# Reordered opening phase: broadcast of the conditioning row, first RMSNorm by half sequence, keep-warm transposes, early projections, and a later slot for the output-weight factors

A Trainium2 kernel in Tile, reviewed for correctness before it was run.

## The reference

~~~python
import math
import jax, jax.numpy as jnp
from jax import lax
import numpy as np
D_MODEL = 1024
BATCH = 1
SEQ = 1024
DEPTH = 1
D_RNN = D_MODEL
RNN_HEADS = 8
RNN_BLOCK = D_RNN // RNN_HEADS
RNN_CONV = 4
RG_C = 8.0
ATT_HEADS = 8
HEAD_DIM = 128
ATT_WIDTH = ATT_HEADS * HEAD_DIM
Q_BLOCK = 128
D_FF = 3 * D_MODEL
FFN_CONV = 3
EPS = 1e-6
IN_SPLITS = (D_RNN, D_RNN, ATT_WIDTH, ATT_WIDTH, ATT_WIDTH, D_MODEL, D_MODEL)
D_IN = sum(IN_SPLITS)
kernel_name = "hybrid_rglru_stickbreak_adaln_convffn"
def rmsnorm(x, g):
    x32 = x.astype(jnp.float32)
    y = x32 * lax.rsqrt(jnp.mean(x32 * x32, axis=-1, keepdims=True) + EPS)
    return (y * g.astype(jnp.float32)).astype(x.dtype)
def causal_dwconv(x, w, b):
    k_w = w.shape[0]
    s = x.shape[1]
    xp = jnp.pad(x, ((0, 0), (k_w - 1, 0), (0, 0)))
    out = b + w[0] * xp[:, 0:s]
    for k in range(1, k_w):
        out = out + w[k] * xp[:, k:k + s]
    return out
def rg_lru(x, wa, ba, wx, bx, lam):
    b_, s_, c_ = x.shape
    xh = x.reshape(b_, s_, RNN_HEADS, RNN_BLOCK)
    r = jax.nn.sigmoid(jnp.einsum('bshi,hij->bshj', xh, wa).reshape(b_, s_, c_) + ba)
    i = jax.nn.sigmoid(jnp.einsum('bshi,hij->bshj', xh, wx).reshape(b_, s_, c_) + bx)
    log_a = -RG_C * r.astype(jnp.float32) * jax.nn.softplus(-lam.astype(jnp.float32))
    a = jnp.exp(log_a)
    mult = jnp.sqrt(-jnp.expm1(2.0 * log_a))
    u = mult * (i * x).astype(jnp.float32)
    def step(h, inp):
        a_t, u_t = inp
        h = a_t * h + u_t
        return h, h
    h0 = jnp.zeros((b_, c_), jnp.float32)
    _, hs = lax.scan(step, h0, (jnp.swapaxes(a, 0, 1), jnp.swapaxes(u, 0, 1)))
    return jnp.swapaxes(hs, 0, 1).astype(x.dtype)
def head_rmsnorm(x, g):
    return rmsnorm(x, g)
def stick_breaking_attention(q, k, v):
    b_, s_, h_, d_ = q.shape
    nb = s_ // Q_BLOCK
    scale = 1.0 / math.sqrt(d_)
    kh = jnp.transpose(k, (0, 2, 1, 3))
    vh = jnp.transpose(v, (0, 2, 1, 3))
    qb = jnp.transpose(q.reshape(b_, nb, Q_BLOCK, h_, d_), (1, 0, 3, 2, 4))
    key_pos = jnp.arange(s_)
    def one_block(args):
        q_blk, blk = args
        q_pos = blk * Q_BLOCK + jnp.arange(Q_BLOCK)
        mask = key_pos[None, :] < q_pos[:, None]
        z = jnp.einsum('bhqd,bhkd->bhqk', q_blk, kh).astype(jnp.float32) * scale
        log_beta = jax.nn.log_sigmoid(z)
        log_1mb = jnp.where(mask, log_beta - z, 0.0)
        suffix = lax.cumsum(log_1mb, axis=3, reverse=True) - log_1mb
        attn = jnp.where(mask, jnp.exp(log_beta + suffix), 0.0)
        return jnp.einsum('bhqk,bhkd->bhqd', attn.astype(v.dtype), vh)
    out = lax.map(one_block, (qb, jnp.arange(nb)))
    return jnp.transpose(out, (1, 0, 3, 2, 4)).reshape(b_, s_, h_ * d_)
def setup_inputs(seed: int = 0) -> dict:
    key = jax.random.key(seed)
    ks = jax.random.split(key, 24)
    n = jax.random.normal
    L, D = DEPTH, D_MODEL
    u = jax.random.uniform(ks[10], (L, D_RNN), minval=0.9, maxval=0.999)
    a0 = u ** (1.0 / RG_C)
    lam = jnp.log(a0) - jnp.log1p(-a0)
    return {
        "x": n(ks[0], (BATCH, SEQ, D), jnp.float32),
        "c": n(ks[1], (BATCH, D), jnp.float32),
        "ada_w": n(ks[2], (L, D, 6 * D), jnp.float32) * (0.5 * D ** -0.5),
        "ada_b": n(ks[3], (L, 6 * D), jnp.float32) * 0.01,
        "norm1_g": 1.0 + 0.05 * n(ks[4], (L, D), jnp.float32),
        "w_in": n(ks[5], (L, D, D_IN), jnp.float32) * D ** -0.5,
        "conv_w": n(ks[6], (L, RNN_CONV, D_RNN), jnp.float32) * RNN_CONV ** -0.5,
        "conv_b": n(ks[7], (L, D_RNN), jnp.float32) * 0.01,
        "rg_wa": n(ks[8], (L, RNN_HEADS, RNN_BLOCK, RNN_BLOCK), jnp.float32) * RNN_BLOCK ** -0.5,
        "rg_ba": n(ks[9], (L, D_RNN), jnp.float32) * 0.01,
        "rg_wx": n(ks[11], (L, RNN_HEADS, RNN_BLOCK, RNN_BLOCK), jnp.float32) * RNN_BLOCK ** -0.5,
        "rg_bx": n(ks[12], (L, D_RNN), jnp.float32) * 0.01,
        "rg_lambda": lam.astype(jnp.float32),
        "q_norm_g": 1.0 + 0.05 * n(ks[13], (L, HEAD_DIM), jnp.float32),
        "k_norm_g": 1.0 + 0.05 * n(ks[14], (L, HEAD_DIM), jnp.float32),
        "w_out": n(ks[15], (L, D, D), jnp.float32) * D ** -0.5,
        "norm2_g": 1.0 + 0.05 * n(ks[16], (L, D), jnp.float32),
        "ffn_up": n(ks[17], (L, D, 2 * D_FF), jnp.float32) * D ** -0.5,
        "ffn_conv_w": n(ks[18], (L, FFN_CONV, 2 * D_FF), jnp.float32) * FFN_CONV ** -0.5,
        "ffn_conv_b": n(ks[19], (L, 2 * D_FF), jnp.float32) * 0.01,
        "ffn_down": n(ks[20], (L, D_FF, D), jnp.float32) * D_FF ** -0.5,
    }
def reference(x, c, ada_w, ada_b, norm1_g, w_in, conv_w, conv_b, rg_wa, rg_ba, rg_wx, rg_bx,
              rg_lambda, q_norm_g, k_norm_g, w_out, norm2_g, ffn_up, ffn_conv_w, ffn_conv_b,
              ffn_down):
    b_, s_, d_ = x.shape
    cuts = np.cumsum(IN_SPLITS)[:-1].tolist()
    for l in range(DEPTH):
        mod = c @ ada_w[l] + ada_b[l]
        sh1, sc1, gt1, sh2, sc2, gt2 = [m[:, None, :] for m in jnp.split(mod, 6, axis=-1)]
        h = rmsnorm(x, norm1_g[l]) * (1.0 + sc1) + sh1
        p = h @ w_in[l]
        xr, yr, q, k, v, ga, gb = jnp.split(p, cuts, axis=-1)
        xr = causal_dwconv(xr, conv_w[l], conv_b[l])
        y_a = rg_lru(xr, rg_wa[l], rg_ba[l], rg_wx[l], rg_bx[l], rg_lambda[l]) * jax.nn.gelu(yr)
        q = head_rmsnorm(q.reshape(b_, s_, ATT_HEADS, HEAD_DIM), q_norm_g[l])
        k = head_rmsnorm(k.reshape(b_, s_, ATT_HEADS, HEAD_DIM), k_norm_g[l])
        v = v.reshape(b_, s_, ATT_HEADS, HEAD_DIM)
        y_b = stick_breaking_attention(q, k, v)
        mix = jax.nn.sigmoid(ga) * y_a + jax.nn.sigmoid(gb) * y_b
        x = x + gt1 * (mix @ w_out[l])
        h2 = rmsnorm(x, norm2_g[l]) * (1.0 + sc2) + sh2
        up = causal_dwconv(h2 @ ffn_up[l], ffn_conv_w[l], ffn_conv_b[l])
        g_ff, v_ff = jnp.split(up, 2, axis=-1)
        x = x + gt2 * ((jax.nn.gelu(g_ff) * v_ff) @ ffn_down[l])
    return x
_drawn_inputs = setup_inputs
def setup_inputs(seed=0):
    import zlib
    import numpy as np
    out = dict(_drawn_inputs(seed))
    spreads = {}
    factors = {'ada_b': 2.856,
     'conv_b': 5.451,
     'rg_ba': 64.0,
     'rg_bx': 25.317,
     'q_norm_g': 8.0,
     'k_norm_g': 8.0,
     'ffn_conv_b': 8.0}
    for name, (base, spread) in spreads.items():
        noise = np.random.default_rng([zlib.crc32(name.encode()), seed]).standard_normal(out[name].shape)
        drawn = base * np.exp(spread * noise) if base else spread * noise
        out[name] = __import__('jax').numpy.asarray(drawn.astype(out[name].dtype))
    for name, factor in factors.items():
        out[name] = (out[name] * factor).astype(out[name].dtype)
    return out
~~~

## The kernel before

This version passed the check below.

Parts that the change does not touch are left out, as marked.

~~~python
import math
from contextlib import ExitStack
import concourse.bass as bass
import concourse.tile as tile
from concourse import mybir
from concourse._compat import with_exitstack
from concourse.masks import make_identity
F32 = mybir.dt.float32
F32R = mybir.dt.float32r
I32 = mybir.dt.int32
BF16 = mybir.dt.bfloat16
AF = mybir.ActivationFunctionType
ALU = mybir.AluOpType
P = 128
S = 1024
D = 1024
NB = D // P
H2 = 512
HEADS = 8
DFF = 3072
NF = DFF // P
NK = NF // 2
EPS = 1e-6
RG_C = 8.0
COLS = [("g1", 8), ("cb", 8), ("ba", 8), ("bx", 8), ("lam", 8), ("g2", 8), ("gq", 1), ("gk", 1), ("cw", 32),
        ("ab", 48), ("fb", 48), ("fw", 144)]
BUFS = {"raw": 2, "wh": 4, "wl": 4, "pre": 4, "beta": 3, "sg": 4}
WHOLE = (5, 7)
AHEAD = 2000
@with_exitstack
def trunk(ctx, tc, x, x_t, c, cols, ada_t, w_in, rg_w, w_out, ffn_up, ffn_down, out):
# ... lines 32 to 38 left out
    cst = ctx.enter_context(tc.tile_pool(name="cst", bufs=1))
    A = ctx.enter_context(tc.tile_pool(name="A", bufs=32))
    B = ctx.enter_context(tc.tile_pool(name="B", bufs=8))
    W = ctx.enter_context(tc.tile_pool(name="W", bufs=2))
    def atile(name):
        return A.tile([P, H2], F32R, tag="a", name=name)
    def btile(name):
        return B.tile([P, S], F32, tag="b", name=name)
    def lo_of(out_, full, hi_):
        return tt(out=out_, in0=full, in1=hi_.bitcast(F32), op=ALU.subtract)
    ident = cst.tile([P, P], F32, name="ident")
    make_identity(nc, ident)
    sel = W.tile([P, 4, P], F32, tag="raw", name="sel").rearrange("p k m -> p (k m)")[:, :256].rearrange("p (a b) -> p a b", a=16)
    nc.gpsimd.memset(sel, 0.0)
    nc.gpsimd.affine_select(out=sel, in_=sel, compare_op=ALU.not_equal, fill=1.0, base=0,
                            pattern=[[1, 16], [-1, 16]], channel_multiplier=0)
    selr = cst.tile([P, 16, 16], F32R, name="selr")
    nc.vector.tensor_copy(selr, sel)
    par = cst.tile([P, sum(k for _, k in COLS)], F32, name="par")
    nc.sync.dma_start(par, cols)
    mod = cst.tile([P, 48], F32, name="mod")
    first, n0 = {}, 0
    for name, k in COLS:
        first[name] = n0
        n0 += k
    def col(name, j=0, k=1):
        return par[:, first[name] + j:first[name] + j + k]
    one = ExitStack()
    pp = one.enter_context(tc.tile_pool(name="m1p", bufs=1, space=bass.MemoryType.PSUM))
    cb = one.enter_context(tc.tile_pool(name="cb", bufs=1)).tile([P, D], F32, name="cb")
    gqs = cst.tile([P, 1], F32, name="gqs")
    def rsqrt(pool, src, p, n, scale, name):
        size = max(n, P) if pool is m1 else 4
        m, r, t = (pool.tile([P, size], F32, tag=f"rs_{k}", name=f"{name}{k}", bufs=1)[:p, :n] for k in "mrt")
        y = pool.tile([P, size], I32, tag="rs_y", name=name + "y", bufs=1)[:p, :n]
        tsc(out=m, in0=src, scalar1=scale, scalar2=EPS, op0=ALU.mult, op1=ALU.add)
        tsc(out=y, in0=m.bitcast(I32), scalar1=1, scalar2=None, op0=ALU.logical_shift_right)
        tsc(out=y, in0=y, scalar1=-1.0, scalar2=float(0x5F3759DF), op0=ALU.mult, op1=ALU.add)
        cur = y.bitcast(F32)
        for _ in range(3):
            stt(out=t, in0=cur, scalar=-0.5, in1=cur, op0=ALU.mult, op1=ALU.mult)
            tt(out=t, in0=t, in1=m, op=ALU.mult)
            stt(out=r, in0=t, scalar=1.5, in1=cur, op0=ALU.add, op1=ALU.mult)
            cur = r
        return r
    hi = [[None, None] for _ in range(NB)]
    lo = [[None, None] for _ in range(NB)]
    s1 = cst.tile([P, NB], F32, name="s1")
    s2 = cst.tile([P, NB], F32, name="s2")
    sp8 = cst.tile([P, NB], F32, name="sp8")
    nsp8 = cst.tile([P, NB], F32, name="nsp8")
    m1 = one.enter_context(tc.tile_pool(name="m1", bufs=1))
    def wsplit(w, j, n, name, ahead=AHEAD, lo_eng=None):
        kk = 4 // n
        parts = []
        with tc.high_priority(offset=ahead):
            for i in range(NB // kk):
                raw = W.tile([P, kk, n * P], F32, tag="raw", name=f"{name}r{i}", bufs=2)
                for b in range(n):
                    nc.sync.dma_start(raw[:, :, b * P:(b + 1) * P], w[j + b, :, kk * i:kk * i + kk, :])
                wh = W.tile([P, kk, n * P], F32R, tag="wh", name=f"{name}h{i}", bufs=4)
                wl = W.tile([P, kk, n * P], F32R, tag="wl", name=f"{name}l{i}", bufs=4)
                nc.scalar.copy(wh, raw)
                (lo_eng or nc.vector).tensor_tensor(out=wl, in0=raw, in1=wh.bitcast(F32), op=ALU.subtract)
                parts.append((wh, wl))
        return parts
    def dot(t, n):
        stt(out=t, in0=t, scalar=1.0, in1=cb, op0=ALU.mult, op1=ALU.mult, accum_out=mod[:, n:n + 1])
    def modulate(t, n):
        dot(t, n)
        tt(out=mod[:, n:n + 1], in0=mod[:, n:n + 1], in1=col("ab", n), op=ALU.add)
    def halves(t, hf):
        return t[:, hf * H2:(hf + 1) * H2]
    def gemm(acc, parts, hi, lo, hfs, ks=range(NB)):
        for k in ks:
            wh, wl = parts[k // 4]
            for i, (w, r) in enumerate(((wh, hi), (wh, lo), (wl, hi))):
                for hf in hfs:
                    mm(acc[hf], w[:, k % 4], r[k][hf], start=(k == 0 and i == 0), stop=(k == NB - 1 and i == 2))
    ab1 = cst.tile([P, NB], F32, name="ab1")
    nc.vector.tensor_scalar_add(ab1, col("ab", 8, 8), 1.0)
    ada_rows = ada_t.rearrange("(n p) k -> n p k", p=P)
    def load_modulation(j):
        if j % 4 < 2:
            both = m1.tile([P, 2, D], F32, tag=("vh", "vl")[j % 4], name=f"ada{j}")
            sc, sh = both[:, 0], both[:, 1]
        else:
            sc, sh = (m1.tile([P, D], F32, tag=tag, name=f"ada{n}", bufs=2) for tag, n in (("al", 8 + j), ("ah", j)))
        nc.sync.dma_start(sc, ada_rows[8 + j])
        nc.sync.dma_start(sh, ada_rows[j])
        return sc, sh
    def scale_shift(j, sc, sh):
        dot(sc, 8 + j)
        dot(sh, j)
        stt(out=s1[:, j:j + 1], in0=mod[:, 8 + j:9 + j], scalar=ab1[:, j:j + 1], in1=col("g1", j),
            op0=ALU.add, op1=ALU.mult)
        tt(out=mod[:, j:j + 1], in0=mod[:, j:j + 1], in1=col("ab", j), op=ALU.add)
    def first_load(comp, rtag):
        raws = []
        for i in range(2):
            raw = (W if rtag == "raw" else m1).tile([P, 4, P], F32, tag=rtag, name=f"w{comp}_0r{i}", bufs=BUFS[rtag])
            nc.sync.dma_start(raw, w_in[comp * NB, :, 4 * i:4 * i + 4, :])
            raws.append(raw)
        return raws
    def first_split(comp, raws, htag, ltag):
        parts = []
        for i, raw in enumerate(raws):
            wh = (W if htag == "wh" else m1).tile([P, 4, P], F32R, tag=htag, name=f"w{comp}_0h{i}", bufs=BUFS[htag])
            wl = (W if ltag == "wl" else m1).tile([P, 4, P], F32R, tag=ltag, name=f"w{comp}_0l{i}", bufs=BUFS[ltag])
            nc.scalar.copy(wh, raw)
            parts.append((wh, wl))
        return parts
    def first_rest(comp, raws):
        for (wh, wl), raw in zip(first_w[comp], raws):
            lo_of(wl, raw, wh)
    ss = cst.tile([P, NB], F32, name="ss")
    FIRST = ((3, "acc"), (2, "z"), (6, "tp"))
    with tc.manual_schedule():
        xr = [btile(f"xr{t}") for t in range(NB)]
        raws, ada = {}, {}
        nc.sync.dma_start(cb, c.broadcast_to((P, D)))
        ada = {0: load_modulation(0)}
        for t in range(NB):
            nc.sync.dma_start(xr[t], x[t * P:(t + 1) * P, :])
        raws = {3: first_load(3, "raw"), 2: first_load(2, "pre")}
        ada[1] = load_modulation(1)
        raws[6] = first_load(6, "pre")
        for j in range(2, 6):
            ada[j] = load_modulation(j)
        first_w, hn = {}, {}
        def squares(t):
            junk = m1.tile([P, D], F32, tag="y", name=f"junk1_{t}", bufs=2)
            act(junk, xr[t], AF.Square, accum_out=ss[:, t:t + 1])
        def weights(comp, htag, ltag):
            first_w[comp] = first_split(comp, raws[comp], htag, ltag)
            first_rest(comp, raws[comp])
        def norm(on_act):
            r = rsqrt(m1, ss, P, NB, 1.0 / D, "r1")
            for t in range(NB):
                if t in on_act:
                    act(xr[t], xr[t], AF.Identity, scale=r[:, t:t + 1])
                else:
                    tsc(out=xr[t], in0=xr[t], scalar1=r[:, t:t + 1], scalar2=None, op0=ALU.mult)
        def channels(n):
            j, hf = units[n]
            px = pp.tile([P, H2], F32, tag=("st", "py")[n % 2], name=f"px{j}_{hf}", bufs=1)
            for u in range(4):
                nc.tensor.transpose(px[:, u * P:(u + 1) * P], xr[4 * hf + u][:, j * P:(j + 1) * P], ident)
            hi[j][hf] = atile(f"hh{j}_{hf}")
            hn[n] = m1.tile([P, H2], F32, tag="prr", name=f"hn{j}_{hf}", bufs=4)
            for dst in (hi[j][hf], hn[n]):
                act(dst, px, AF.Identity, bias=mod[:, j:j + 1], scale=s1[:, j:j + 1])
        def rest(n):
            j, hf = units[n]
            lo[j][hf] = atile(f"hl{j}_{hf}")
            lo_of(lo[j][hf], hn.pop(n), hi[j][hf])
        units = [(j, hf) for j in range(NB) for hf in range(2)]
        first_acc = {comp: [pp.tile([P, H2], F32, tag=tag, name=f"acc{comp}_0_{hf}", bufs=2) for hf in range(2)]
                     for comp, tag in FIRST}
        scale_shift(0, *ada.pop(0))
        for t in range(NB):
            squares(t)
        first_w[3] = first_split(3, raws[3], "wh", "wl")
        norm((3, 4))
        first_rest(3, raws[3])
        for n in range(2):
            channels(n)
            rest(n)
        weights(2, "wh", "wl")
        for hf in range(2):
            gemm(first_acc[3], first_w[3], hi, lo, (hf,), (0,))
        scale_shift(1, *ada.pop(1))
        weights(6, "beta", "sg")
        for n, (j, hf) in enumerate(units):
            if n + 2 < len(units):
                channels(n + 2)
                rest(n + 2)
            for comp, _ in FIRST[n < 2:]:
                gemm(first_acc[comp], first_w[comp], hi, lo, (hf,), (j,))
            if n % 2 == 0 and n // 2 + 2 < NB:
                scale_shift(n // 2 + 2, *ada.pop(n // 2 + 2))
            elif n // 2 + 6 < NB:
                ada[n // 2 + 6] = load_modulation(n // 2 + 6)
    lam = col("lam", 0, 8)
    tu = cst.tile([P, NB], F32, name="tu")
    ts_ = cst.tile([P, NB], F32, name="ts_")
    tz = cst.tile([P, NB], F32, name="tz")
    act(tu, lam, AF.Abs)
    act(tu, tu, AF.Exp, scale=-1.0)
    nc.vector.tensor_scalar_add(ts_, tu, 2.0)
    nc.vector.reciprocal(ts_, ts_)
    tt(out=ts_, in0=ts_, in1=tu, op=ALU.mult)
    tt(out=tz, in0=ts_, in1=ts_, op=ALU.mult)
    nc.vector.memset(tu, 1.0 / 17)
    for m in (15, 13, 11, 9, 7, 5, 3, 1):
        tt(out=tu, in0=tu, in1=tz, op=ALU.mult)
        nc.vector.tensor_scalar_add(tu, tu, 1.0 / m)
    tt(out=tu, in0=tu, in1=ts_, op=ALU.mult)
    tsc(out=tz, in0=lam, scalar1=-1.0, scalar2=0.0, op0=ALU.mult, op1=ALU.max)
    stt(out=sp8, in0=tu, scalar=2.0, in1=tz, op0=ALU.mult, op1=ALU.add)
    nc.vector.tensor_scalar_mul(sp8, sp8, RG_C)
    nc.vector.tensor_scalar_mul(nsp8, sp8, -1.0)
    nc.vector.tensor_scalar_mul(gqs, col("gq"), 1.0 / math.sqrt(P))
    mix = []
    dram = ctx.enter_context(tc.tile_pool(name="dr", bufs=1, space=bass.MemoryType.DRAM))
    ybd = dram.tile([HEADS, P, S], F32, name="ybd")
    gts = dram.tile([2, D], F32, name="gts")
    rkd = dram.tile([HEADS, S], F32, name="rkd")
    x2d = dram.tile([NB, P, D], F32, name="x2d")
    yed = dram.tile([NF, P, S], F32, name="yed")
    td = dram.tile([NF, P, S], F32, name="td")
    wsd = dram.tile([8, NK, P, H2], F32, name="wsd")
    opd = dram.tile([8, NB // 2, P, 2, H2], F32, name="opd")
    def proj(comp, h, evac):
        parts = wsplit(w_in, comp * NB + h, 1, f"w{comp}_{h}") if h or comp not in first_acc else None
        for hf in range(2):
            if parts:
                acc = pp.tile([P, H2], F32, tag="acc", name=f"acc{comp}_{h}_{hf}", bufs=2)
                gemm({hf: acc}, parts, hi, lo, (hf,))
            else:
                acc = first_acc[comp][hf]
            with tc.high_priority(offset=AHEAD):
                evac(hf, acc)
    def pre(name):
        return m1.tile([P, H2], F32, tag="pre", name=name, bufs=4)
    def prr(name):
        return m1.tile([P, H2], F32R, tag="prr", name=name, bufs=4)
    def squares(st, base, hf, acc, nm):
        sh, sq, sl_ = prr(f"sh{nm}"), pre(f"sq{nm}"), prr(f"sl{nm}")
        act(sh, acc, AF.Square)
        act(sq, acc, AF.Square)
        lo_of(sl_, sq, sh)
        for s_ in (sh, sl_):
            for t in range(4):
                row = base + 4 * hf + t
                mm(st, selr[:, row], s_[:, t * P:(t + 1) * P], start=(row == 0 and s_ is sh),
                   stop=(row == 15 and s_ is sl_))
    def qk(h):
        st = pp.tile([P, H2], F32, tag="st", name=f"st{h}", bufs=1)[:16, :P]
        kg = [None, None]
        def evac_k(hf, acc):
            kg[hf] = pre(f"kg{h}_{hf}")
            act(kg[hf], acc, AF.Identity, scale=col("gk"))
            squares(st, 0, hf, acc, f"k{h}_{hf}")
        qh = B.tile([P, S], F32R, tag="b", name=f"qh{h}")
        ql = B.tile([P, S], F32R, tag="b", name=f"ql{h}")
        def evac_q(hf, acc):
            act(halves(qh, hf), acc, AF.Identity, scale=gqs)
            stt(out=halves(ql, hf), in0=acc, scalar=gqs, in1=halves(qh, hf).bitcast(F32),
                op0=ALU.mult, op1=ALU.subtract)
            squares(st, 8, hf, acc, f"q{h}_{hf}")
        proj(3, h, evac_k)
        proj(2, h, evac_q)
        with tc.high_priority(offset=AHEAD):
            r16 = rsqrt(m1, st, 16, P, 1.0 / P, f"r{h}")
            ptr = pp.tile([P, H2], F32, tag="st", name=f"rt{h}", bufs=1)[:, :16]
            nc.tensor.transpose(ptr, r16, ident[:16, :16])
            rkq = m1.tile([P, 24], F32, tag="rkq", name=f"rkq{h}", bufs=2)
            nc.vector.tensor_copy(rkq[:, 0:16], ptr)
            nc.vector.tensor_scalar_mul(rkq[:, 16:24], ptr[:, 8:16], -1.0)
            nc.sync.dma_start(rkd[h].rearrange("(t p) -> t p", p=P), r16[:NB])
            kh = B.tile([P, S], F32R, tag="b", name=f"kh{h}")
            kl = B.tile([P, S], F32R, tag="b", name=f"kl{h}")
            for hf in range(2):
                rb = m1.tile([P, H2], F32, tag="prr", name=f"rb{h}_{hf}", bufs=4)
                nc.sync.dma_start(rb, halves(rkd[h:h + 1], hf).broadcast_to((P, H2)))
                tt(out=kg[hf], in0=rb, in1=kg[hf], op=ALU.mult)
                nc.scalar.copy(halves(kh, hf), kg[hf])
                lo_of(halves(kl, hf), kg[hf], halves(kh, hf))
        return qh, ql, kh, kl, rkq
    def values(h):
        parts = wsplit(w_in, 4 * NB + h, 2, f"wv{h}")
        vh = m1.tile([P, NB, 2 * P], F32R, tag="vh", name=f"vh{h}")
        vl = m1.tile([P, NB, 2 * P], F32R, tag="vl", name=f"vl{h}")
        for tq in range(4):
            hf = tq // 2
            acc = pp.tile([P, H2], F32, tag="acc", name=f"accv{h}_{tq}", bufs=2)
            for k in range(NB):
                wh, wl = parts[k // 2]
                for t in range(2):
                    ts_ = slice((tq % 2 * 2 + t) * P, (tq % 2 * 2 + t + 1) * P)
                    for i, (r, w) in enumerate(((hi, wh), (hi, wl), (lo, wh))):
                        mm(acc[:, t * 2 * P:(t + 1) * 2 * P], r[k][hf][:, ts_], w[:, k % 2],
                           start=(k == 0 and i == 0 and t == 0),
                           stop=(k == NB - 1 and i == 2 and t == 1), skip_group_check=True)
            with tc.high_priority(offset=AHEAD):
                sl = slice(2 * tq, 2 * tq + 2)
                src = acc.rearrange("p (t d) -> p t d", t=2)
                nc.scalar.copy(vh[:, sl], src)
                lo_of(vl[:, sl], src, vh[:, sl])
        return vh, vl
    def attention(h, y, qh, ql, kh, kl, rkq, vt):
        vh, vl = vt
        d0 = (h % 2) * P
        for g in range(NB // 2):
            nslab = (2 * g + 5) // 4
            ah = [m1.tile([P, 4, 2, P], F32R, tag="ah", name=f"ah{h}_{g}_{i}", bufs=2) for i in range(nslab)]
            al = [m1.tile([P, 4, 2, P], F32R, tag="al", name=f"al{h}_{g}_{i}", bufs=2) for i in range(nslab)]
            for e in range(2):
# ... lines 338 to 341 left out
                for i in range((qb + 4) // 4 - 1, -1, -1):
# ... lines 343 to 345 left out
                    z = pp.tile([P, H2], F32, tag="z", name=f"z{h}_{qb}_{i}", bufs=2)
# ... lines 347 to 349 left out
                    beta = m1.tile([P, H2], F32, tag="beta", name=f"beta{h}_{qb}_{i}", bufs=3)
                    st = m1.tile([P, H2 + 1], F32, tag="st", name=f"stk{h}_{qb}_{i}", bufs=3)
# ... lines 352 to 368 left out
                    tp = pp.tile([P, H2], F32, tag="tp", name=f"tp{h}_{qb}_{i}", bufs=2)
# ... lines 370 to 374 left out
            ada = m1.tile([P, D], F32, tag="ada", name=f"ada{h}_{g}")
# ... lines 376 to 379 left out
            py = pp.tile([P, H2], F32, tag="py", name=f"py{h}_{g}", bufs=1)
# ... lines 381 to 388 left out
    def down_sums(slot):
        for q in range(48 * slot // 32, 48 * (slot + 1) // 32):
            k, i = divmod(q, 4)
            if i == 0:
                wds[k] = [m1.tile([P, H2], F32, tag="wd", name=f"wd{k}_{n}", bufs=4) for n in range(4)]
# ... lines 394 to 401 left out
    def gate_b(h):
        sg = []
        def evac_g(hf, acc):
            g = m1.tile([P, H2], F32, tag="sg", name=f"sg{h}_{hf}", bufs=4)
# ... lines 406 to 409 left out
    def gate_row(i):
        n = (16, 40)[i]
        ptr = pp.tile([P, H2], F32, tag="st", name=f"gt{i}p", bufs=1)[:NB, :P]
        nc.tensor.transpose(ptr, mod[:, n:n + 8], ident)
        row = m1.tile([P, P], F32, tag="rs_m", name=f"gt{i}r")[:NB]
        nc.vector.tensor_copy(row, ptr)
        nc.sync.dma_start(gts[i].rearrange("(t p) -> t p", p=P), row)
    for h in range(HEADS):
        y = m1.tile([P, S], F32, tag="y", name=f"yb{h}", bufs=2)
# ... lines 419 to 438 left out
    fps = banks.enter_context(tc.tile_pool(name="fps", bufs=2, space=bass.MemoryType.PSUM))
    def acc_tile(name):
        return fps.tile([P, S], F32, tag="acc", name=name, bufs=3)
    m3 = ctx.enter_context(tc.tile_pool(name="m3", bufs=2, side="right"))
    KO = NB // 2
    with ExitStack() as both:
        wo1 = both.enter_context(tc.tile_pool(name="wo1", bufs=1))
        gt1 = wo1.tile([P, D], F32, name="gt1", bufs=1)
        nc.sync.dma_start(gt1, gts[0:1].broadcast_to((P, D)))
        ob = {}
        def pair_tile(name):
            return wo1.tile([P, 2, H2], F32R, tag="op", name=name, bufs=6)
        def out_factors(k, step):
# ... lines 452 to 456 left out
            if step == 0:
                ob[k] = []
                for n, (kh_, nf) in enumerate(((0, 0), (0, 1), (1, 1), (1, 0))):
                    b = wo1.tile([P, H2], F32, tag=f"ob{n}", name=f"ob{n}_{k}", bufs=1)
                    r0 = (kh_ * KO + k) * P
                    nc.sync.dma_start(b, w_out[r0:r0 + P, nf * H2:(nf + 1) * H2])
                    ob[k].append(b)
                for n, b in enumerate(ob[k]):
                    tt(out=b, in0=b, in1=halves(gt1, n in (1, 2)), op=ALU.mult)
                for n, i in ((1, 0), (3, 2), (2, 3)):
                    keep_parts(n, ob[k][i])
            else:
                b = ob.pop(k)
                for n, dst, a, op, c_ in ((7, 2, 1, ALU.subtract, 2), (5, 1, 0, ALU.subtract, 1), (6, 0, 2, ALU.subtract, 0),
                                          (4, 3, 3, ALU.add, 0)):
                    tt(out=b[dst], in0=b[a], in1=b[c_], op=op)
                for n, i in ((7, 2), (5, 1), (6, 0), (4, 3)):
                    keep_parts(n, b[i])
        m2 = both.enter_context(tc.tile_pool(name="m2", bufs=2))
        def proj2(comp, h):
            parts = wsplit(w_in, comp * NB + h, 1, f"w{comp}_{h}")
            acc = acc_tile(f"acc{comp}_{h}")
            gemm([halves(acc, 0), halves(acc, 1)], parts, hi, lo, (0, 1))
            return acc
        def t2(tag, h, hf, dt=F32, bufs=2):
            return m2.tile([P, H2], dt, tag=tag, name=f"{tag}{h}_{hf}", bufs=bufs)
        order = [None]
        def act_next(*args, **kw):
            with tc.issue_after(order[0]) if order[0] is not None else ExitStack():
                order[0] = act(*args, **kw).ins
        def lru_head(h):
            acc = proj2(0, h)
            raw = m2.tile([P, 2, P], F32, tag="rg", name=f"rg{h}")
            nc.sync.dma_start(raw, rg_w[h])
            gh = m2.tile([P, 2, P], F32R, tag="rgh", name=f"rgh{h}")
            gl = m2.tile([P, 2, P], F32R, tag="rgl", name=f"rgl{h}")
            nc.scalar.copy(gh, raw)
            lo_of(gl, raw, gh)
            xcs = []
            with tc.high_priority(offset=AHEAD):
                for hf in range(2):
                    o = hf * H2
                    xc = t2("xc", h, hf)
                    act(xc, acc[:, o:o + H2], AF.Identity, bias=col("cb", h), scale=col("cw", 3 * NB + h))
                    for d in (1, 2, 3):
                        i0 = max(0, d - o)
                        stt(out=xc[:, i0:], in0=acc[:, o + i0 - d:o + H2 - d], scalar=col("cw", (3 - d) * NB + h),
                            in1=xc[:, i0:], op0=ALU.mult, op1=ALU.add)
                    xcs.append(xc)
            rs, is_ = [], []
            for hf in range(2):
                xh, xl = t2("xh", h, hf, F32R, 1), t2("xl", h, hf, F32R, 1)
                nc.scalar.copy(xh, xcs[hf])
                lo_of(xl, xcs[hf], xh)
                for i, (b, nm, lst) in enumerate((("ba", "r", rs), ("bx", "i", is_))):
                    pg = fps.tile([P, H2], F32, tag="px", name=f"pg{h}_{hf}_{b}", bufs=2)
                    mm(pg, gh[:, i], xh, start=True, stop=False)
                    mm(pg, gh[:, i], xl, start=False, stop=False)
                    mm(pg, gl[:, i], xh, start=False, stop=True)
                    dst = t2(nm, h, hf)
                    act_next(dst, pg, AF.Sigmoid, bias=col(b, h))
                    lst.append(dst)
            ths = []
            for hf in range(2):
                th = t2("th", h, hf)
                act_next(th, rs[hf], AF.Tanh, scale=sp8[:, h:h + 1])
                tt(out=is_[hf], in0=is_[hf], in1=xcs[hf], op=ALU.mult)
                ths.append(th)
            return rs, is_, ths
        def lru_tail(h, rs, is_, ths):
            as_, hs = [], []
            for hf in range(2):
                a, th = t2("aa", h, hf), ths[hf]
                act_next(a, rs[hf], AF.Exp, scale=nsp8[:, h:h + 1])
                act(rs[hf], a, AF.Square)
                stt(out=th, in0=rs[hf], scalar=1.0, in1=th, op0=ALU.add, op1=ALU.mult)
                as_.append(a)
            for hf in range(2):
                act_next(ths[hf], ths[hf], AF.Sqrt)
                tt(out=is_[hf], in0=is_[hf], in1=ths[hf], op=ALU.mult)
                y = t2("hs", h, hf)
                nc.vector.tensor_tensor_scan(out=y, data0=as_[hf], data1=is_[hf],
                                             initial=0.0 if hf == 0 else hs[0][:, H2 - 1:H2],
                                             op0=ALU.mult, op1=ALU.add)
                hs.append(y)
            return hs
        def gate(comp, h, func):
            acc = proj2(comp, h)
            gs = []
            for hf in range(2):
                gs.append(t2(f"gate{comp}", h, hf))
                with tc.high_priority(offset=AHEAD):
                    act_next(gs[hf], halves(acc, hf), func)
            return gs
        for h in range(HEADS):
            mix.append(btile(f"mix{h}"))
            nc.sync.dma_start(mix[h], ybd[h])
            out_factors(*divmod(h, 2))
            head = lru_head(h)
            gelu = gate(1, h, AF.Gelu_apprx_tanh)
            hs = lru_tail(h, *head)
            ga = gate(5, h, AF.Sigmoid) if h >= len(early_ga) else [halves(early_ga[h], hf) for hf in range(2)]
            for g in (gelu, ga):
                for hf in range(2):
                    tt(out=hs[hf], in0=hs[hf], in1=g[hf], op=ALU.mult)
            for hf in range(2):
                tt(out=halves(mix[h], hf), in0=halves(mix[h], hf), in1=hs[hf], op=ALU.add)
        banks.close()
        banks = ExitStack()
        fps = banks.enter_context(tc.tile_pool(name="fpb", bufs=2, space=bass.MemoryType.PSUM, reuse_waits="tile"))
        def bank(b, name):
            return fps.tile([P, H2], F32, tag=f"bk{b}", name=name, bufs=1)
# ... lines 569 to 577 left out
        bz = [bank(b, f"oz{b}") for b in (0, 1, 4, 5)]
        by = None
        def keep_tile(tag, n, name):
            return m2.tile([P, H2], F32, tag=tag, name=name, bufs=n)
        OUT = (1, 2, 6, 5, 3, 7, 4)
        osteps = [(n, k) for n in OUT for k in range(KO)]
        oleft, oright, xs = {}, {}, {}
        x1s = [W.tile([P, H2], F32, tag="wl", name=f"x1s{k}", bufs=4) for k in range(KO)]
        x2s = [keep_tile(tag, 2, f"x2s{k}") for k, tag in enumerate(("gate1", "gate1", "gate5", "gate5"))]
        def out_left(s_):
            n, k = osteps[s_]
            full = {1: halves(mix[k], 0), 2: halves(mix[KO + k], 0), 4: halves(mix[KO + k], 1), 5: x1s[k], 6: x2s[k],
                    3: x2s[k], 7: halves(mix[k], 1)}[n]
            if n == 4:
                both_ = B.tile([P, S], F32R, tag="b", name=f"o{s_}")
                oleft[s_] = halves(both_, 0), halves(both_, 1)
            else:
                oleft[s_] = atile(f"oh{s_}"), atile(f"ol{s_}")
            nc.scalar.copy(oleft[s_][0], full)
            lo_of(oleft[s_][1], full, oleft[s_][0])
        def out_right(s_):
            if s_ < len(osteps):
                oright[s_] = pair_tile(f"or{s_}")
                nc.sync.dma_start(oright[s_].bitcast(F32), opd[osteps[s_]])
        def out_mm(s_, t):
            n, k = osteps[s_]
            (lh, ll), r = oleft[s_], oright[s_]
            for i, (a, b) in enumerate(((lh, 0), (lh, 1), (ll, 0))):
                mm({2: bz, 7: by, 4: by}.get(n, bx)[t], a[:, t * P:(t + 1) * P], r[:, b],
                   start=(n in (1, 2, 7) and k == 0 and i == 0), stop=(n in (2, 3, 4) and k == KO - 1 and i == 2),
                   skip_group_check=True)
        def x_half(t, nf):
            if (t, nf) in xs:
# ... lines 611 to 617 left out
        ss2 = m3.tile([P, 2 * NB], F32, tag="ss2", name="ss2", bufs=1)
        def sum_done(t, nf):
            nc.sync.dma_start(x2d[t][:, nf * H2:(nf + 1) * H2], xs[t, nf])
            junk = m2.tile([P, D], BF16, tag="hs", name=f"junk2_{t}_{nf}")
            act(junk[:, :H2], xs[t, nf], AF.Square, accum_out=ss2[:, 2 * t + nf:2 * t + nf + 1])
        def roots(t0, n):
            sums_ = m3.tile([P, 4], F32, tag="ssum", name=f"ssum{t0}")[:, :n]
            both_ = ss2[:, 2 * t0:2 * (t0 + n)].rearrange("p (t f) -> p t f", f=2)
            tt(out=sums_, in0=both_[:, :, 0], in1=both_[:, :, 1], op=ALU.add)
            root = m3.tile([P, 4], F32, tag="root", name=f"root{t0}")[:, :n]
            r2 = m3.tile([P, 4], F32, tag="r2", name=f"r2_{t0}")[:, :n]
            tsc(out=sums_, in0=sums_, scalar1=1.0 / D, scalar2=EPS, op0=ALU.mult, op1=ALU.add)
            act(root, sums_, AF.Sqrt)
            nc.vector.reciprocal(r2, root)
            return {t: r2[:, t - t0:t - t0 + 1] for t in range(t0, t0 + n)}
        x2 = {}
        def over_norm(rs):
            for t, r2 in rs.items():
                x2[t] = btile(f"x2n{t}")
                act(halves(x2[t], 0), xs[t, 0], AF.Identity, scale=r2)
                tsc(out=halves(x2[t], 1), in0=xs[t, 1], scalar1=r2, scalar2=None, op0=ALU.mult)
        def x12(k):
            tt(out=x1s[k], in0=halves(mix[k], 1), in1=halves(mix[KO + k], 1), op=ALU.add)
            tt(out=x2s[k], in0=x1s[k], in1=halves(mix[k], 0), op=ALU.add)
        for s_ in range(5):
            out_right(s_)
# ... lines 644 to 660 left out
        def first_half(q):
            n, i = 1 + q // 4, q % 4
            h_, l_ = atile(f"b{n}h{i}"), atile(f"b{n}l{i}")
            hn = m3.tile([P, H2], F32, tag="hn", name=f"hn0_{q}", bufs=3)
# ... lines 665 to 667 left out
        def in_turn(tag, name, dt, n_w, n_f, count={}):
            n = count[tag] = count.get(tag, -1) + 1
            if n % (n_w + n_f) < n_w:
                return W.tile([P, H2], dt, tag=tag, name=name, bufs=n_w)
            return F.tile([P, H2], dt, tag=tag, name=name, bufs=n_f)
        def part_tiles(f, n):
            if n == 5:
                return [F.tile([P, H2], F32R, tag=f"x1{a}", name=f"u{a}{f}_5", bufs=2) for a in "hl"]
# ... lines 676 to 679 left out
        EARLY = 6
# ... lines 681 to 692 left out
        def w_raw(name):
            return W.tile([P, H2], F32, tag="raw", name=name, bufs=2)
# ... lines 695 to 769 left out
    H = ctx.enter_context(tc.tile_pool(name="H", bufs=24, reuse_waits="tile"))
    F = ctx.enter_context(tc.tile_pool(name="F", bufs=1, reuse_waits="tile"))
    def htile(name, dt=F32R):
        return H.tile([P, H2], dt, tag="h", name=name)
    RAWS = {"R": 3, "Q": 2, "a": 1, "d": 2}
    def load(f, key, row, half):
        raw[f, key] = F.tile([P, H2], F32, tag=f"raw{key}", name=f"{key}{f}", bufs=RAWS[key])
# ... lines 777 to 815 left out
    def early(f, n):
        if n == 1:
            banks_of[f] = bank_tile(f"e{f}"), F.tile([P, S], F32, tag="es", name=f"es{f}", bufs=3)
# ... lines 819 to 845 left out
    def begin(f):
# ... lines 847 to 849 left out
        if f < EARLY:
            yg = begun_early.pop(f)
            product(bx, f, 6, True, False)
            yv = F.tile([P, S], F32, tag="es", name=f"yv{f}", bufs=3)
# ... lines 854 to 859 left out
    def up(f, extra={}):
# ... lines 861 to 876 left out
        else:
# ... lines 878 to 885 left out
            conv_ = dict(enumerate(conv_, 1))
        def total(dst, bank):
            if is_early:
                tt(out=dst, in0=bank, in1=p1, op=ALU.add)
# ... lines 890 to 927 left out
    t4s = [F.tile([P, H2], F32, tag="raw", name=f"t4_{i}", bufs=4) for i in range(4)]
# ... lines 929 to 931 left out
    with tc.high_priority(offset=AHEAD):
        def early_raw(q, key):
            t = F.tile([P, H2], F32, tag=f"raw{key}", name=f"e{q}", bufs=RAWS[key]) if key else w_raw(f"e{q}")
# ... lines 935 to 944 left out
    def second_half(i):
        normed(1, i, (b12[i],))
        normed(1, 4 + i, (b22[i],))
        t3[i] = m3.tile([P, H2], F32, tag="hn", name=f"t3_{i}", bufs=3)
        tt(out=t3[i], in0=b12[i], in1=b22[i], op=ALU.subtract)
        plus_parts(t2s[i], t3[i], 1, i, ALU.subtract)
        stt(out=b12[i], in0=t2s[i], scalar=-1.0, in1=b22[i], op0=ALU.mult, op1=ALU.subtract)
    def plus_parts(dst, src, n, i, op):
        for part in Bm[n]:
            tt(out=dst, in0=src, in1=part[i].bitcast(F32), op=op)
# ... lines 955 to 957 left out
    def early_part(q):
        if q < 2 * EARLY:
            f, n = turns[q]
            parts_of(f, n, n)
            if q == 6:
                early_load(*turns[11], F.tile([P, H2], F32, tag="rawa", name="e11", bufs=RAWS["a"]))
# ... lines 964 to 975 left out
    with tc.manual_schedule():
# ... lines 977 to 991 left out
        ORDER = (1, 2, 7, 6, 5, 3, 4)
# ... lines 993 to 996 left out
        gt2 = [F.tile([P, H2], F32, tag=f"x1{a}", name=f"gt2{a}", bufs=2) for a in "hl"]
# ... lines 998 to 1001 left out
        def own(name, count=[0]):
            tag, bufs = (("rawR", 3), ("rawQ", 2), ("rawd", 2))[count[0] % 3]
            count[0] += 1
            return F.tile([P, H2], F32, tag=tag, name=name, bufs=bufs)
# ... lines 1006 to 1047 left out
        fps = ctx.enter_context(tc.tile_pool(name="dps", bufs=4, space=bass.MemoryType.PSUM, reuse_waits="tile"))
        later = [do for step in conv_steps(NF - 1) for do in step]
        def banks4(at, name):
            return [fps.tile([P, H2], F32, tag=f"d{b}", name=f"{name}{t}", bufs=1) for t, b in enumerate(at)]
# ... lines 1052 to 1055 left out
        def store(t, nf, src):
            nc.sync.dma_start(out[t * P:(t + 1) * P, nf * H2:(nf + 1) * H2], src)
        def gated(blocks, mul=True, keep_=False):
            xts = {}
            def fetch(t, nf):
# ... lines 1061 to 1066 left out
        for b in range(8):
            fps.tile([P, H2], F32, tag=f"d{b}", name=f"d{b}", bufs=1)
# ... lines 1069 to 1101 left out
        LAST = 4
# ... lines 1103 to 1137 left out
def kernel(**inputs):
# ... lines 1139 to 1142 left out
    for name, a in lay_out(inputs).items():
        arrays[f"in_{name}_dram"] = a
        args.append(nc.dram_tensor(f"in_{name}_dram", a.shape, mybir.dt.from_np(a.dtype), kind="ExternalInput").ap())
    args.append(nc.dram_tensor("out_0_dram", (1, S, D), F32, kind="ExternalOutput").ap())
# ... lines 1147 to 1151 left out
~~~

## The change

The change shortens the start of the kernel. It loads `c` as one row and spreads it with a K=1 matmul, normalises the first four row blocks before the other four arrive, and begins the first projection early. Softplus moves into the DMA wait, and the Newton rsqrt becomes a ScalarE Sqrt and a reciprocal. Dummy transposes are meant to keep the PE clock up while data arrives, weight halves are split just before they are needed, and `out_factors` moves to the end of each head's trip.

~~~diff
--- before.py
+++ after.py
@@ -132,113 +132,181 @@
         dot(sh, j)
         stt(out=s1[:, j:j + 1], in0=mod[:, 8 + j:9 + j], scalar=ab1[:, j:j + 1], in1=col("g1", j),
             op0=ALU.add, op1=ALU.mult)
         tt(out=mod[:, j:j + 1], in0=mod[:, j:j + 1], in1=col("ab", j), op=ALU.add)
-    def first_load(comp, rtag):
-        raws = []
-        for i in range(2):
-            raw = (W if rtag == "raw" else m1).tile([P, 4, P], F32, tag=rtag, name=f"w{comp}_0r{i}", bufs=BUFS[rtag])
-            nc.sync.dma_start(raw, w_in[comp * NB, :, 4 * i:4 * i + 4, :])
-            raws.append(raw)
-        return raws
-    def first_split(comp, raws, htag, ltag):
-        parts = []
-        for i, raw in enumerate(raws):
+    ss = cst.tile([P, NB], F32, name="ss")
+    rs = cst.tile([P, 2 * NB], F32, name="rs")
+    ones = m1.tile([P, P], F32, tag="rs_t", name="ones")[:1]
+    nc.vector.memset(ones, 1.0)
+    tu = cst.tile([P, NB], F32, name="tu")
+    ts_ = cst.tile([P, NB], F32, name="ts_")
+    tz = cst.tile([P, NB], F32, name="tz")
+    FIRST = ((3, "acc"), (2, "z"), (6, "tp"))
+    FIRST_COLS = 2 * P
+    with tc.manual_schedule():
+        xr = [btile(f"xr{t}") for t in range(NB)]
+        raws, ada = {}, {}
+        crow = m1.tile([1, D], F32, tag="ada", name="crow")
+        def load_x(t):
+            nc.sync.dma_start(xr[t], x[t * P:(t + 1) * P, :])
+        def softplus():
+            lam = col("lam", 0, 8)
+            act(tu, lam, AF.Abs)
+            act(tu, tu, AF.Exp, scale=-1.0)
+            act(rs[:, :1], tu[:, :1], AF.Sqrt)
+            nc.vector.tensor_scalar_add(ts_, tu, 2.0)
+            nc.vector.reciprocal(ts_, ts_)
+            tt(out=ts_, in0=ts_, in1=tu, op=ALU.mult)
+            tt(out=tz, in0=ts_, in1=ts_, op=ALU.mult)
+            nc.vector.memset(tu, 1.0 / 17)
+            for m in (15, 13, 11, 9, 7, 5, 3, 1):
+                tt(out=tu, in0=tu, in1=tz, op=ALU.mult)
+                nc.vector.tensor_scalar_add(tu, tu, 1.0 / m)
+            tt(out=tu, in0=tu, in1=ts_, op=ALU.mult)
+            tsc(out=tz, in0=lam, scalar1=-1.0, scalar2=0.0, op0=ALU.mult, op1=ALU.max)
+            stt(out=sp8, in0=tu, scalar=2.0, in1=tz, op0=ALU.mult, op1=ALU.add)
+            nc.vector.tensor_scalar_mul(sp8, sp8, RG_C)
+            nc.vector.tensor_scalar_mul(nsp8, sp8, -1.0)
+        def spread_c():
+            for hf in range(2):
+                pc = pp.tile([P, H2], F32, tag=("st", "py")[hf], name=f"pc{hf}", bufs=1)
+                mm(pc, ones, halves(crow, hf), start=True, stop=True)
+                nc.scalar.copy(halves(cb, hf), pc)
+        junks = {}
+        def squares(t):
+            junks[t] = m1.tile([P, D], F32, tag="y", name=f"junk1_{t}", bufs=2)
+            act(junks[t], xr[t], AF.Square, accum_out=ss[:, t:t + 1])
+        def keep_awake(t, n):
+            for i in range(n):
+                px = pp.tile([P, H2], F32, tag=("st", "py")[i % 2], name=f"aw{t}_{i}", bufs=1)
+                nc.tensor.transpose(px[:, :P], junks[t][:, :P], ident)
+        def weights(comp, i, htag, ltag):
+            raw = raws.pop((comp, i))
             wh = (W if htag == "wh" else m1).tile([P, 4, P], F32R, tag=htag, name=f"w{comp}_0h{i}", bufs=BUFS[htag])
             wl = (W if ltag == "wl" else m1).tile([P, 4, P], F32R, tag=ltag, name=f"w{comp}_0l{i}", bufs=BUFS[ltag])
             nc.scalar.copy(wh, raw)
-            parts.append((wh, wl))
-        return parts
-    def first_rest(comp, raws):
-        for (wh, wl), raw in zip(first_w[comp], raws):
             lo_of(wl, raw, wh)
-    ss = cst.tile([P, NB], F32, name="ss")
-    FIRST = ((3, "acc"), (2, "z"), (6, "tp"))
-    with tc.manual_schedule():
-        xr = [btile(f"xr{t}") for t in range(NB)]
-        raws, ada = {}, {}
-        nc.sync.dma_start(cb, c.broadcast_to((P, D)))
-        ada = {0: load_modulation(0)}
-        for t in range(NB):
-            nc.sync.dma_start(xr[t], x[t * P:(t + 1) * P, :])
-        raws = {3: first_load(3, "raw"), 2: first_load(2, "pre")}
+            first_w.setdefault(comp, []).append((wh, wl))
+        def load_w(comp, i):
+            rtag = "raw" if comp == 3 else "pre"
+            raws[comp, i] = (W if rtag == "raw" else m1).tile([P, 4, P], F32, tag=rtag, name=f"w{comp}_0r{i}", bufs=BUFS[rtag])
+            nc.sync.dma_start(raws[comp, i], w_in[comp * NB, :, 4 * i:4 * i + 4, :])
+        def root(hf):
+            ts4 = slice(4 * hf, 4 * hf + 4)
+            m, r = rs[:, ts4], rs[:, NB + 4 * hf:NB + 4 * hf + 4]
+            tsc(out=m, in0=ss[:, ts4], scalar1=1.0 / D, scalar2=EPS, op0=ALU.mult, op1=ALU.add)
+            act(m, m, AF.Sqrt)
+            nc.vector.reciprocal(r, m)
+        def over_norm(t, sl, on_act):
+            r = rs[:, NB + t:NB + t + 1]
+            if on_act:
+                act(xr[t][:, sl], xr[t][:, sl], AF.Identity, scale=r)
+            else:
+                tsc(out=xr[t][:, sl], in0=xr[t][:, sl], scalar1=r, scalar2=None, op0=ALU.mult)
+        def first_cols(hf):
+            for u in range(4):
+                over_norm(4 * hf + u, slice(0, FIRST_COLS), u == 3)
+        def other_cols(t):
+            over_norm(t, slice(FIRST_COLS, D), False)
+        def transposed(u_):
+            j, hf = u_
+            px_of[u_] = pp.tile([P, H2], F32, tag=("st", "py")[hf], name=f"px{j}_{hf}", bufs=1)
+            for u in range(4):
+                nc.tensor.transpose(px_of[u_][:, u * P:(u + 1) * P], xr[4 * hf + u][:, j * P:(j + 1) * P], ident)
+        def modulated(u_):
+            j, hf = u_
+            hi[j][hf] = atile(f"hh{j}_{hf}")
+            hn[u_] = m1.tile([P, H2], F32, tag="prr", name=f"hn{j}_{hf}", bufs=4)
+            px = px_of.pop(u_)
+            for dst in (hi[j][hf], hn[u_]):
+                act(dst, px, AF.Identity, bias=mod[:, j:j + 1], scale=s1[:, j:j + 1])
+        def rest(u_):
+            j, hf = u_
+            lo[j][hf] = atile(f"hl{j}_{hf}")
+            lo_of(lo[j][hf], hn.pop(u_), hi[j][hf])
+        def channels(u_):
+            transposed(u_)
+            modulated(u_)
+            rest(u_)
+        def products(comp, u_):
+            gemm(first_acc[comp], first_w[comp], hi, lo, (u_[1],), (u_[0],))
+        px_of, hn, first_w = {}, {}, {}
+        units = [(j, hf) for j in range(NB) for hf in range(2)]
+        nc.sync.dma_start(crow, c)
+        load_x(0)
+        load_x(1)
+        both = m1.tile([P, 2, D], F32, tag="vh", name="ada0")
+        nc.sync.dma_start(both[:, 0], ada_rows[8])
+        load_x(2)
+        nc.sync.dma_start(both[:, 1], ada_rows[0])
+        ada[0] = both[:, 0], both[:, 1]
+        load_x(3)
+        load_w(3, 0)
+        for t in range(4, NB):
+            load_x(t)
+        load_w(2, 0)
         ada[1] = load_modulation(1)
-        raws[6] = first_load(6, "pre")
-        for j in range(2, 6):
+        load_w(6, 0)
+        ada[2] = load_modulation(2)
+        for comp in (3, 2, 6):
+            load_w(comp, 1)
+        for j in range(3, 6):
             ada[j] = load_modulation(j)
-        first_w, hn = {}, {}
-        def squares(t):
-            junk = m1.tile([P, D], F32, tag="y", name=f"junk1_{t}", bufs=2)
-            act(junk, xr[t], AF.Square, accum_out=ss[:, t:t + 1])
-        def weights(comp, htag, ltag):
-            first_w[comp] = first_split(comp, raws[comp], htag, ltag)
-            first_rest(comp, raws[comp])
-        def norm(on_act):
-            r = rsqrt(m1, ss, P, NB, 1.0 / D, "r1")
-            for t in range(NB):
-                if t in on_act:
-                    act(xr[t], xr[t], AF.Identity, scale=r[:, t:t + 1])
-                else:
-                    tsc(out=xr[t], in0=xr[t], scalar1=r[:, t:t + 1], scalar2=None, op0=ALU.mult)
-        def channels(n):
-            j, hf = units[n]
-            px = pp.tile([P, H2], F32, tag=("st", "py")[n % 2], name=f"px{j}_{hf}", bufs=1)
-            for u in range(4):
-                nc.tensor.transpose(px[:, u * P:(u + 1) * P], xr[4 * hf + u][:, j * P:(j + 1) * P], ident)
-            hi[j][hf] = atile(f"hh{j}_{hf}")
-            hn[n] = m1.tile([P, H2], F32, tag="prr", name=f"hn{j}_{hf}", bufs=4)
-            for dst in (hi[j][hf], hn[n]):
-                act(dst, px, AF.Identity, bias=mod[:, j:j + 1], scale=s1[:, j:j + 1])
-        def rest(n):
-            j, hf = units[n]
-            lo[j][hf] = atile(f"hl{j}_{hf}")
-            lo_of(lo[j][hf], hn.pop(n), hi[j][hf])
-        units = [(j, hf) for j in range(NB) for hf in range(2)]
         first_acc = {comp: [pp.tile([P, H2], F32, tag=tag, name=f"acc{comp}_0_{hf}", bufs=2) for hf in range(2)]
                      for comp, tag in FIRST}
+        spread_c()
+        softplus()
+        for t in range(4):
+            squares(t)
+            if t == 2:
+                keep_awake(2, 8)
         scale_shift(0, *ada.pop(0))
-        for t in range(NB):
+        keep_awake(3, 10)
+        root(0)
+        first_cols(0)
+        transposed((0, 0))
+        weights(3, 0, "wh", "wl")
+        squares(4)
+        modulated((0, 0))
+        rest((0, 0))
+        for t in range(4):
+            other_cols(t)
+        transposed((1, 0))
+        products(3, (0, 0))
+        for t in range(5, NB):
             squares(t)
-        first_w[3] = first_split(3, raws[3], "wh", "wl")
-        norm((3, 4))
-        first_rest(3, raws[3])
-        for n in range(2):
-            channels(n)
-            rest(n)
-        weights(2, "wh", "wl")
+            keep_awake(t, 5)
+        root(1)
+        first_cols(1)
+        transposed((0, 1))
+        modulated((0, 1))
+        rest((0, 1))
+        weights(2, 0, "wh", "wl")
+        products(3, (0, 1))
+        scale_shift(1, *ada.pop(1))
+        weights(6, 0, "beta", "sg")
         for hf in range(2):
-            gemm(first_acc[3], first_w[3], hi, lo, (hf,), (0,))
-        scale_shift(1, *ada.pop(1))
-        weights(6, "beta", "sg")
-        for n, (j, hf) in enumerate(units):
+            products(2, (0, hf))
+        modulated((1, 0))
+        rest((1, 0))
+        channels((1, 1))
+        for t in range(4, NB):
+            other_cols(t)
+        for hf in range(2):
+            products(6, (0, hf))
+        scale_shift(2, *ada.pop(2))
+        for n in range(2, len(units)):
+            u_ = units[n]
             if n + 2 < len(units):
-                channels(n + 2)
-                rest(n + 2)
-            for comp, _ in FIRST[n < 2:]:
-                gemm(first_acc[comp], first_w[comp], hi, lo, (hf,), (j,))
+                channels(units[n + 2])
+            for comp, _ in FIRST:
+                products(comp, u_)
             if n % 2 == 0 and n // 2 + 2 < NB:
                 scale_shift(n // 2 + 2, *ada.pop(n // 2 + 2))
-            elif n // 2 + 6 < NB:
-                ada[n // 2 + 6] = load_modulation(n // 2 + 6)
-    lam = col("lam", 0, 8)
-    tu = cst.tile([P, NB], F32, name="tu")
-    ts_ = cst.tile([P, NB], F32, name="ts_")
-    tz = cst.tile([P, NB], F32, name="tz")
-    act(tu, lam, AF.Abs)
-    act(tu, tu, AF.Exp, scale=-1.0)
-    nc.vector.tensor_scalar_add(ts_, tu, 2.0)
-    nc.vector.reciprocal(ts_, ts_)
-    tt(out=ts_, in0=ts_, in1=tu, op=ALU.mult)
-    tt(out=tz, in0=ts_, in1=ts_, op=ALU.mult)
-    nc.vector.memset(tu, 1.0 / 17)
-    for m in (15, 13, 11, 9, 7, 5, 3, 1):
-        tt(out=tu, in0=tu, in1=tz, op=ALU.mult)
-        nc.vector.tensor_scalar_add(tu, tu, 1.0 / m)
-    tt(out=tu, in0=tu, in1=ts_, op=ALU.mult)
-    tsc(out=tz, in0=lam, scalar1=-1.0, scalar2=0.0, op0=ALU.mult, op1=ALU.max)
-    stt(out=sp8, in0=tu, scalar=2.0, in1=tz, op0=ALU.mult, op1=ALU.add)
-    nc.vector.tensor_scalar_mul(sp8, sp8, RG_C)
-    nc.vector.tensor_scalar_mul(nsp8, sp8, -1.0)
+            elif n // 2 + 5 < NB:
+                ada[n // 2 + 5] = load_modulation(n // 2 + 5)
+            if n in (3, 4, 5):
+                weights(*(((3, 1, "wh", "wl"), (2, 1, "wh", "wl"), (6, 1, "beta", "sg"))[n - 3]))
     nc.vector.tensor_scalar_mul(gqs, col("gq"), 1.0 / math.sqrt(P))
     mix = []
     dram = ctx.enter_context(tc.tile_pool(name="dr", bufs=1, space=bass.MemoryType.DRAM))
     ybd = dram.tile([HEADS, P, S], F32, name="ybd")
@@ -550,9 +618,8 @@
             return gs
         for h in range(HEADS):
             mix.append(btile(f"mix{h}"))
             nc.sync.dma_start(mix[h], ybd[h])
-            out_factors(*divmod(h, 2))
             head = lru_head(h)
             gelu = gate(1, h, AF.Gelu_apprx_tanh)
             hs = lru_tail(h, *head)
             ga = gate(5, h, AF.Sigmoid) if h >= len(early_ga) else [halves(early_ga[h], hf) for hf in range(2)]
@@ -560,8 +627,9 @@
                 for hf in range(2):
                     tt(out=hs[hf], in0=hs[hf], in1=g[hf], op=ALU.mult)
             for hf in range(2):
                 tt(out=halves(mix[h], hf), in0=halves(mix[h], hf), in1=hs[hf], op=ALU.add)
+            out_factors(*divmod(h, 2))
         banks.close()
         banks = ExitStack()
         fps = banks.enter_context(tc.tile_pool(name="fpb", bufs=2, space=bass.MemoryType.PSUM, reuse_waits="tile"))
         def bank(b, name):
~~~

## The check

The check is the build for the chip, then a run in the instruction-level simulator with its race detector on. The run must end, and the outputs must be finite and agree with the reference within bounds. The ways it can end:

A. it passes
B. a data race: two accesses to the same memory (SBUF, PSUM or DRAM) that nothing orders, a PSUM bank conflict among them
C. a semaphore race: a wait that different increments can meet, or an increment or clear that is not ordered with a wait and can change what the wait sees
D. deadlock or hang: instructions wait on each other for ever, whether the build finds the cycle, the simulator stops, or the run times out
E. NaN or inf turns up in an output or on the way
F. wrong values: finite, but they differ from the reference by more than the check allows
G. a read of memory that was never written or still holds another tile's data, or an access out of bounds
H. the build refuses the kernel: no space, an operand or instruction that the hardware rules do not allow, or a check of the builder such as low-precision accumulation
I. the chip stops the program with an error

## The review, before the run

**PSUM slots.** `pp` has five tags: `acc`, `z` and `tp` with two bufs each, `st` and `py` with one each, so all eight banks are taken. `first_acc` holds the six banks of `acc`, `z` and `tp`. Everything else in the opening shares `st` and `py`: `pc`, the `aw` tiles and `px`.

The order of first writes and last reads in `st` is as follows.
- `pc0` is read by `nc.scalar.copy`. `aw2_*` and `aw3_*` are touched only by PE. `px0_0` is read by `modulated((0, 0))` before `transposed((1, 0))`. These are fine.
- `transposed((1, 0))` takes `tag=("st", "py")[hf]` with hf=0, so `px1_0` also sits in `st`. Its only reader is `modulated((1, 0))`, placed far below.
- Next comes `for t in range(5, NB): squares(t); keep_awake(t, 5)`. `keep_awake` uses `("st", "py")[i % 2]`, so its five transposes go st, py, st, py, st. `aw5_0` needs `st` while `px1_0` is unread.

Now follow the engines in written order.
- PE stops at `aw5_0` until `modulated((1, 0))` has read `px1_0`. Behind it wait the rest of `keep_awake`, `transposed((0, 1))` and all later products.
- ACT runs `squares(5)` and `squares(6)`. `squares(7)` needs the `y` slot of `junk1_5` (two bufs), which the stopped `keep_awake(5, 5)` must read. Even without that, `modulated((0, 1))` precedes `modulated((1, 0))` and needs `px0_1`, which PE writes after `aw5_0`.
- So PE waits for ACT and ACT waits for PE. No DMA or DVE instruction can free `st`.

The escape would be a scheduler that pulls `modulated((1, 0))` ahead on ACT. Its other inputs come from `scale_shift(1)`, which could be made ready. However, this code is inside `tc.manual_schedule()`, and its fine placement of ACT work only makes sense if each engine keeps the written order. The old code queued `load_modulation(4)` before `scale_shift(0)` released `vh`. That shows waits across engines are allowed, but it does not show reordering within one engine. The old `channels` read each `px` at once, so it never held a bank across other PE work. The Trainium skill's TensorE page also says ACT's queue is strict FIFO, so the chip would not rescue the order either.

**Checked and sound.**
- `raw`: two tiles for comp 3. `pre`: four tiles for comps 2 and 6. `wh`/`wl`: four each. `beta` and `sg`: two each. All are within `BUFS`.
- Second weight halves arrive at n=3, 4 and 5. They are first used at j=4, which is n=8.
- `scale_shift(2)` runs before the loop, then 3 to 7 at n=2, 4, 6, 8, 10. Each precedes its `channels`.
- `ada[6]` and `ada[7]` load at n=3 and n=5, after the releases of `ada[2]` and `ada[3]`.
- `FIRST_COLS` = 256 covers j=0 and j=1. `other_cols` precedes every j≥2 transpose of its half.
- `ones` is [1,128] and `crow` halves are [1,512], giving a [128,512] output, one bank. Tag `ada` is sized by its largest tile.
- `junk` tiles are fully written before `keep_awake` reads them. The `aw` outputs are never read.
- `rs[:, :1]` from the early Sqrt is overwritten by `root(0)`. `mean + EPS` is positive, and the Sqrt and reciprocal pair is accurate enough.
- Accumulation flags are unchanged: j=0 is still the first matmul of each half.
- The rebound names (`over_norm`, `squares`, `both`) are redefined only after their last use here.
- `out_factors` keeps its step 0, step 1 alternation and finishes before `opd` is read.
- The extra SBUF is one small `rs` tile.

The least trustworthy place is `px1_0` held in the single `st` bank across `keep_awake(5..7)`.

Chances: A 17, B 1, C 1, D 74, E 1, F 2, G 1, H 3, I 0.

Forecast: D

## The result

The version deadlocked.

~~~text
DeadlockException: Deadlock detected!
Tile ada0_1_1147 (needed by I-1148, InstDMACopy from kernel.py::444) is waiting for a slot of tag 'ada' of pool 'm1' (bufs=1); all of that tag's slots are held by ada0_0_1080.
Tile wd1_0_1361 (needed by I-1365, InstDMACopy from kernel.py::464) is waiting for a slot of tag 'wd' of pool 'm1' (bufs=4); all of that tag's slots are held by wd0_0_1084, wd0_1_1085, wd0_2_1086, wd0_3_1087.
Tile ada5_155 (needed by I-156, InstDMACopy from kernel.py::127) is waiting for a slot of tag 'vl' of pool 'm1' (bufs=1); all of that tag's slots are held by ada1_133.
Tile wv0r1_812 (needed by I-813, InstDMACopy from kernel.py::98) is waiting for a slot of tag 'raw' of pool 'W' (bufs=2); all of that tag's slots are held by w3_0r1_142, wv0r0_805.
Tile aw5_0_285 (needed by I-286, InstMatmult from kernel.py::181) is waiting for a slot of tag 'st' of pool 'm1p' (bufs=1); all of that tag's slots are held by px1_0_275.
Tile junk1_7_307 (needed by I-308, InstActivation from kernel.py::177) is waiting for a slot of tag 'y' of pool 'm1' (bufs=2); all of that tag's slots are held by junk1_5_283, junk1_6_295.
If the tiles on a line above must be live at the same time, raise bufs= for their tag or give some of them another tag.
  line 1215, in kernel: with tile.TileContext(nc, schedule_with_timeline_sim=True) as tc:
~~~

## The repair

A later version passed the same check. Against the failing version:

~~~diff
--- before.py
+++ after.py
@@ -171,19 +171,19 @@
                 pc = pp.tile([P, H2], F32, tag=("st", "py")[hf], name=f"pc{hf}", bufs=1)
                 mm(pc, ones, halves(crow, hf), start=True, stop=True)
                 nc.scalar.copy(halves(cb, hf), pc)
         junks = {}
         def squares(t):
             junks[t] = m1.tile([P, D], F32, tag="y", name=f"junk1_{t}", bufs=2)
             act(junks[t], xr[t], AF.Square, accum_out=ss[:, t:t + 1])
         def keep_awake(t, n):
             for i in range(n):
-                px = pp.tile([P, H2], F32, tag=("st", "py")[i % 2], name=f"aw{t}_{i}", bufs=1)
+                px = pp.tile([P, H2], F32, tag="py", name=f"aw{t}_{i}", bufs=1)
                 nc.tensor.transpose(px[:, :P], junks[t][:, :P], ident)
         def weights(comp, i, htag, ltag):
             raw = raws.pop((comp, i))
             wh = (W if htag == "wh" else m1).tile([P, 4, P], F32R, tag=htag, name=f"w{comp}_0h{i}", bufs=BUFS[htag])
             wl = (W if ltag == "wl" else m1).tile([P, 4, P], F32R, tag=ltag, name=f"w{comp}_0l{i}", bufs=BUFS[ltag])
             nc.scalar.copy(wh, raw)
             lo_of(wl, raw, wh)
             first_w.setdefault(comp, []).append((wh, wl))
         def load_w(comp, i):
~~~

## Why

**The fault.** Two tile families share the one-buffer PSUM tag `st`, and a later claimant sits between the earlier tile's write and its only reader. The lines, in code order inside `tc.manual_schedule()`:

1. `transposed((1, 0))` writes `px1_0`. Its tag is `("st", "py")[hf]` with hf = 0, so it is `st`, one buffer. This is the holder.
2. `for t in range(5, NB):` runs `squares(t)` and `keep_awake(t, 5)`. `keep_awake` takes `tag=("st", "py")[i % 2]`, so i = 0 of t = 5 is `aw5_0`, again in `st`. This is the waiter.
3. `root(1)`, `first_cols(1)`, `transposed((0, 1))`, `modulated((0, 1))`, two `weights` calls and `scale_shift(1, *ada.pop(1))` follow.
4. Only then comes `modulated((1, 0))`, the reader that would free `px1_0`.

**How the cycle closes.**
- PE stops at `aw5_0`, which waits for `px1_0` to be released. The tool prints this pair.
- `squares(5)` and `squares(6)` fill both `y` buffers. `junk1_5` is freed only after the five transposes of `keep_awake(5, 5)`, so `squares(7)` cannot get a slot. The tool prints this too: `junk1_7` waits on `junk1_5` and `junk1_6`.
- On ACT, `modulated((1, 0))` comes after `squares(7)`. It also comes after `modulated((0, 1))`, whose input `px0_1` PE writes after the stopped `aw5_0`.
- On DVE, `modulated((1, 0))` needs `s1` and `mod` from `scale_shift(1)`. That comes after `root(1)`, which reads `ss[:, ts4]` including column 7, the result of `squares(7)`.

So PE waits for ACT, while ACT waits for PE both directly and through DVE.

The line about `ada5` supports the DVE leg. It waits for tag `vl`, held by `ada1`, and `ada1` is read by `scale_shift(1)`. The inputs of that step, `cb`, `ada1` and constant columns, do not depend on the stopped work, which points to the written DVE order as what holds it back.

The remaining lines look like backlog. `w3_0r1` is still held because `weights(3, 1)` runs at n = 3 of the later loop. The `ada0_1`, `wd1_0` and `wv0r1` requests belong to code after this section. Some of their readers are in left-out lines, so their exact chains are not counted out here. All of these lines vanish under a repair that touches none of those tags.

**The repair.** The one changed line makes every `keep_awake` tile use `tag="py"`. After `pc1` is copied out, the `aw` tiles in `py` are written and overwritten by PE alone. The next real `py` tile, `px0_1`, is written after the last `keep_awake`. `st` keeps `px1_0` untouched until `modulated((1, 0))`, and its next claimant is `px2_0`, in the loop after that. PE then runs through, `junk1_5` is released, `squares(7)` runs, and the chain moves.

This removes the slot conflict itself rather than silencing the check; the written order is unchanged. Nothing else in the change was altered: the `c` broadcast, the Sqrt normalisation, the softplus move, the weight halves and the `out_factors` move stayed as they were in the version that passed.

The tool's advice to raise `bufs` does not fit `st`: `acc`, `z`, `tp`, `st` and `py` already use 2+2+2+1+1 = 8 banks. More `y` buffers alone would leave `aw5_0` waiting on `px1_0` (not run).

**Not settled.** The message does not state that `manual_schedule` keeps each engine's written order. The stuck state fits that for the code inside the section; code after it could go ahead, since the load of `wv0r0` already held its slot while the earlier load of `ada5` waited on the same issuing engine. Whether a single bank for the dummy transposes costs time is not shown.

## On a chip

No program reaches the chip, because the cycle is found while the kernel is built. The same per-engine order issued with matching waits would be expected to hang there too, since the Trainium skill's "TensorE: Matmul & The Clock Gate" says ScalarE and VectorE queues are strict FIFO and matmuls keep program order; this rests on that page and the code, and was not run.

## The review in hindsight

The forecast was right, and it named the very tiles the tool printed: "`aw5_0` needs `st` while `px1_0` is unread". The deciding step was listing every claimant of the one-buffer tag in code order, then finding that the reader of `px1_0` came after work that needs the stalled PE. It also found the second link, `squares(7)` waiting for `junk1_5`.

One step was thin. Of `scale_shift(1)` the review says it "could be made ready", which its inputs allow, but it does not add that in the written DVE order it comes after `root(1)`, which reads `ss` column 7 from `squares(7)`. That closes a second leg, and the code showed it. The reliance on written order under `tc.manual_schedule()` was an inference, and the review presented it as one.

## What to carry to other kernels

When filler work such as keep-warm transposes borrows a PSUM tag with one buffer, list every tile of that tag in code order and find each one's last reader. If a claimant stands between a tile's write and that reader, check whether the reader, or any work written ahead of it on its own engine or on the engines that feed it, needs something that the stopped engine does after the claimant. Hoisting a producer while leaving its consumer far below is one change that opens such a gap. Of a long deadlock report, look first for the lines whose holder and waiter lie within the changed section: here the repair changed one line, for the tag of the dummy transposes, and the other lines vanished.
